# A change to a kernel

A Trainium2 kernel in raw Bass. Each change is traced through the code before it is run; then its result is given, and at the end why.

## The inputs

From the reference program:

~~~python
D_MODEL = 1024
BATCH = 1
SEQ = 512
DEPTH = 2
GRID_W = 64
CTX_LEN = 256
HEAD_DIM = 64
FOURIER_WIDTH = D_MODEL // 2
FOURIER_GROUPS = 4
FOURIER_GROUP_DIM = FOURIER_WIDTH // FOURIER_GROUPS
SWA_Q_HEADS = (D_MODEL // 2) // HEAD_DIM
SWA_KV_HEADS = SWA_Q_HEADS // 4
SWA_WINDOW = 128
SWA_BLOCK = 128
NA_HEADS = D_MODEL // HEAD_DIM
NA_ROWS_MAX = 8
NA_COLS = 16
N_EXPERTS = 16
EXPERT_FF = D_MODEL
EC_CAPACITY_FACTOR = 2
ROPE_BASE = 10000.0
EPS = 1e-6
N_EVEN = (DEPTH + 1) // 2
N_ODD = DEPTH // 2
EVEN_IN_WIDTH = FOURIER_WIDTH + (SWA_Q_HEADS + 2 * SWA_KV_HEADS) * HEAD_DIM
EVEN_OUT_WIDTH = FOURIER_WIDTH + SWA_Q_HEADS * HEAD_DIM
ODD_WIDTH = NA_HEADS * HEAD_DIM
kernel_name = 'hybrid_fourier_swa_natten_ecmoe_dit'
_drawn_inputs = setup_inputs
def setup_inputs(seed: int = 0) -> dict:
    key = jax.random.key(seed)
    ks = jax.random.split(key, 24)
    D = D_MODEL
    def nrm(k, shape, s):
        return jax.random.normal(k, shape, jnp.float32) * s
    return {
        'x': nrm(ks[0], (BATCH, SEQ, D), 1.0),
        'c': nrm(ks[1], (BATCH, D), 1.0),
        'ctx': nrm(ks[2], (BATCH, CTX_LEN, D), 1.0),
        'c_ctx': nrm(ks[3], (D,), 1.0),
        'ada_w': nrm(ks[4], (DEPTH, D, 6 * D), 0.5 * D ** -0.5),
        'ada_b': nrm(ks[5], (DEPTH, 6 * D), 0.02),
        'norm1_g': 1.0 + nrm(ks[6], (DEPTH, D), 0.05),
        'norm2_g': 1.0 + nrm(ks[7], (DEPTH, D), 0.05),
        'router_w': nrm(ks[8], (DEPTH, D, N_EXPERTS), D ** -0.5),
        'exp_w_gate': nrm(ks[9], (DEPTH, N_EXPERTS, D, EXPERT_FF), D ** -0.5),
        'exp_w_up': nrm(ks[10], (DEPTH, N_EXPERTS, D, EXPERT_FF), D ** -0.5),
        'exp_w_down': nrm(ks[11], (DEPTH, N_EXPERTS, EXPERT_FF, D), EXPERT_FF ** -0.5),
        'ev_w_in': nrm(ks[12], (N_EVEN, D, EVEN_IN_WIDTH), D ** -0.5),
        'ev_w_out': nrm(ks[13], (N_EVEN, EVEN_OUT_WIDTH, D), EVEN_OUT_WIDTH ** -0.5),
        'ev_q_gain': 1.0 + nrm(ks[14], (N_EVEN, HEAD_DIM), 0.05),
        'ev_k_gain': 1.0 + nrm(ks[15], (N_EVEN, HEAD_DIM), 0.05),
        'ev_sink': nrm(ks[16], (N_EVEN, SWA_Q_HEADS), 1.0),
        'od_w_in': nrm(ks[17], (N_ODD, D, 3 * ODD_WIDTH), D ** -0.5),
        'od_w_out': nrm(ks[18], (N_ODD, ODD_WIDTH, D), ODD_WIDTH ** -0.5),
        'od_q_gain': 1.0 + nrm(ks[19], (N_ODD, HEAD_DIM), 0.05),
        'od_k_gain': 1.0 + nrm(ks[20], (N_ODD, HEAD_DIM), 0.05),
        'od_rpb': nrm(ks[21], (N_ODD, NA_HEADS, 2 * NA_ROWS_MAX - 1, 2 * NA_COLS - 1), 0.1),
    }
def setup_inputs(seed=0):
    import zlib
    import numpy as np
    out = dict(_drawn_inputs(seed))
    spreads = {}
    factors = {'ada_b': 3.022,
     'norm1_g': 5.443,
     'norm2_g': 3.651,
     'ev_q_gain': 8.0,
     'ev_k_gain': 8.0,
     'ev_sink': 8.0,
     'od_q_gain': 8.0,
     'od_k_gain': 8.0,
     'od_rpb': 8.0}
    for name, (base, spread) in spreads.items():
        noise = np.random.default_rng([zlib.crc32(name.encode()), seed]).standard_normal(out[name].shape)
        drawn = base * np.exp(spread * noise) if base else spread * noise
        out[name] = jnp.asarray(drawn.astype(out[name].dtype))
    for name, factor in factors.items():
        out[name] = (out[name] * factor).astype(out[name].dtype)
    return out
~~~

## The kernel

This version passes the check below. Parts that the changes do not touch are left out, as marked.

~~~python
from contextlib import ExitStack
import numpy as np
import concourse.bass as bass
from concourse import mybir
F32 = mybir.dt.float32
BF16 = mybir.dt.bfloat16
U32 = mybir.dt.uint32
ACT = mybir.ActivationFunctionType
ALU = mybir.AluOpType
AX = mybir.AxisListType
P = 128
D = 1024
# ... lines 13 to 30 left out
EXPERTS = 16
CAPX, CAPC = 2 * SEQ // EXPERTS, 2 * CTX // EXPERTS
# ... lines 33 to 49 left out
def program(nc, x, c, ctx, c_ctx, ada_w, ada_b, norm1_g, norm2_g, router_w, exp_w_gate, exp_w_up,
# ... lines 51 to 54 left out
    with stack:
        def sb(name, shape, dt=F32):
            return stack.enter_context(nc.sbuf_tensor(name, shape, dt))
        sems = {}
        def sem(name):
            if name not in sems:
                sems[name] = nc.alloc_semaphore(name=name)
            return sems[name]
        def view(t, col, *dims, p=0, n=P):
            row = t.shape[1] if len(t.shape) == 2 else int(np.prod(t.shape[1:]))
            return bass.AP(t, p * row + col, [[row, n], *[list(d) for d in dims]])
        resid = sb("resid", [P, TT * D])
        ring = sb("ring", [P, SLOTS * SLOT])
        arena = sb("arena", [P, ARENA])
        ident = sb("ident", [P, P])
        ident16 = sb("ident16", [P, P], BF16)
        swa_mask = sb("swa_mask", [P, 2 * P], BF16)
        router = sb("router", [P, KT * EXPERTS])
        small = sb("small", [P, 432])
        offs = sb("offs", [P, 2 * (EXPERTS + 1)], U32)
# ... lines 75 to 179 left out
        def norm_stage(layer, which, tiles, prefetch=None):
# ... lines 181 to 192 left out
            with nc.Block() as block:
                @block.sync
                def _(sp):
# ... lines 196 to 199 left out
                    if which == 2:
                        sp.dma_start(view(router, 0, (EXPERTS, KT), (1, EXPERTS)),
# ... lines 202 to 212 left out
                def _(act):
# ... lines 214 to 238 left out
                    if which == 2:
                        act.wait_ge(sem("lg_shift" + n), 1)
                        nc.scalar.activation(view(small, LG, (1, tiles * EXPERTS)), view(small, LG, (1, tiles * EXPERTS)),
                                             ACT.Exp).then_inc(sem("lg_exp" + n), 1)
                @block.vector
                def _(dve):
# ... lines 245 to 265 left out
                    if which == 2:
                        lg = view(small, LG, (EXPERTS, tiles), (1, EXPERTS))
                        mx = view(small, MISC, (1, tiles))
                        dve.wait_ge(sem("lg_ps" + n), 1)
                        nc.vector.tensor_reduce(mx, bank(4, 0, (EXPERTS, tiles), (1, EXPERTS)), AX.X, ALU.max
                                                ).then_inc(sem("lg_step" + n), 1)
                        dve.wait_ge(sem("lg_step" + n), 1)
                        nc.vector.tensor_tensor(lg, bank(4, 0, (EXPERTS, tiles), (1, EXPERTS)),
                                                view(small, MISC, (1, tiles), (0, EXPERTS)), ALU.subtract
# ... lines 275 to 282 left out
                        nc.vector.tensor_tensor(lg, lg, view(small, MISC + 16, (1, tiles), (0, EXPERTS)), ALU.mult
# ... lines 284 to 287 left out
                        nc.vector.tensor_copy(view(arena, AFF_T, (1, tiles * P), n=EXPERTS),
                                              bank(5, 0, (1, tiles * P), n=EXPERTS)).then_inc(sem("affT" + n), 1)
                @block.tensor
                def _(pe):
# ... lines 292 to 301 left out
                    if which == 2:
                        pe.wait_ge(sem("rt_in" + n), 16)
                        for t in range(tiles):
                            pe.wait_ge(sem("hT_out" + n), t + 1)
                            for k in range(KT):
                                last = nc.tensor.matmul(bank(4, t * EXPERTS, (1, EXPERTS)),
                                                        view(arena, HT_AT + k * width + t * P, (1, P)),
                                                        view(router, k * EXPERTS, (1, EXPERTS)),
# ... lines 310 to 312 left out
                        for t in range(tiles):
                            last = nc.tensor.transpose(bank(5, t * P, (1, P), n=EXPERTS),
                                                       view(small, LG + t * EXPERTS, (1, EXPERTS)), ident[:, :])
                        last.then_inc(sem("affT_ps" + n), 1)
        def job_stage(n, jobs, waits, prefetch=None, vector_first=None):
# ... lines 318 to 772 left out
        def top_k(layer):
            n = f"t{layer}"
            streams = [(0, SEQ, CAPX)] + ([(SEQ, CTX, CAPC)] if layer == 0 else [])
            with nc.Block() as block:
# ... lines 777 to 779 left out
                                 ).then_inc(sem("iota_in" + n), 16)
                    sp.wait_ge(sem("iota_in" + n), 16)
                @block.vector
                def _(dve):
                    step = [0]
                    def stepped(ins):
                        step[0] += 1
                        ins.then_inc(sem("tk" + n), 1)
                        dve.wait_ge(sem("tk" + n), step[0])
                    E = EXPERTS
                    stepped(nc.vector.memset(view(arena, MT, (1, 768), n=E), 0.0))
                    for s, (t0, w, cap) in enumerate(streams):
                        aff = view(arena, AFFW + t0, (1, w), n=E)
                        reps = P // cap
                        for r in range(cap // 8):
                            val = view(arena, IDX + s * 64 + r * 8, (1, 8), n=E)
                            idx = view(arena, IDX + 192 + s * 64 + r * 8, (1, 8), n=E)
                            stepped(nc.vector.max(val, aff))
                            stepped(nc.vector.max_index(idx.bitcast(U32), val, aff))
                            stepped(nc.vector.match_replace(aff, val, aff, -1.0))
                        raw = view(arena, IDX + 192 + s * 64, (1, cap), n=E)
                        num = view(arena, IDX + 320, (1, cap), n=E)
                        stepped(nc.vector.tensor_copy(num, raw.bitcast(U32)))
                        val = view(arena, IDX + s * 64, (1, cap), n=E)
                        for q in range(reps):
                            stepped(nc.vector.tensor_copy(view(arena, MT + s * P + q * cap, (1, cap), n=E), num))
                            stepped(nc.vector.tensor_copy(view(arena, MT + (2 + s) * P + q * cap, (1, cap), n=E), val))
                            stepped(nc.vector.tensor_scalar(view(arena, MT + (4 + s) * P + q * cap, (1, cap), n=E),
                                                            num, float(reps), float(q), ALU.mult, ALU.add))
                    dve.wait_ge(sem("mt_ps" + n), 1)
                    stepped(nc.vector.tensor_copy(view(arena, META, (4, E), (1, 4)),
                                                  bank(0, 0, (1, E), (E, 4))))
                    stepped(nc.vector.tensor_copy(view(arena, META + 4 * E, (1, 4)), view(arena, META + 4 * E - 4, (1, 4))))
                    stepped(nc.vector.tensor_copy(view(offs, 0, (2, E), (1, 2)), bank(0, 4 * E, (1, E), (E, 2))))
                    stepped(nc.vector.tensor_copy(view(offs, 2 * E, (1, 2)), view(offs, 2 * E - 2, (1, 2))))
                @block.tensor
                def _(pe):
                    n_steps = 1 + sum(3 * (cap // 8) + 1 + 3 * (P // cap) for _, _, cap in streams)
                    pe.wait_ge(sem("tk" + n), n_steps)
                    for j in range(6):
                        last = nc.tensor.transpose(bank(0, j * EXPERTS, (1, EXPERTS)),
                                                   view(arena, MT + j * P, (1, P), n=EXPERTS),
                                                   ident[0:EXPERTS, 0:EXPERTS])
                    last.then_inc(sem("mt_ps" + n), 1)
        WCH = SLOTS // 2
        def expert_src(layer, e, ch):
            w = (exp_w_gate, exp_w_up, exp_w_down)[ch // 4]
            r0 = (ch % 4) * 2 * P
            if isinstance(e, int):
                return w[layer, e, r0:r0 + 2 * P, :].rearrange("(k p) n -> p k n", p=P)
            return w[layer, bass.ds(e, 1), r0:r0 + 2 * P, :].rearrange("e (k p) n -> p (e k) n", p=P)
        def ring_chunk(ch):
            return view(ring, ch * 2 * SLOT, (SLOT, 2), (1, SLOT))
        def load_first(layer, chunks):
            def go(sp):
                for ch in chunks:
                    sp.dma_start(ring_chunk(ch), expert_src(layer, 0, ch)).then_inc(sem(f"w{layer}_{ch}"), 16)
            return go
        def mixture(layer, early):
            n = f"m{layer}"
            has_c = layer == 0
            NC = 2 if has_c else 1
            SA = XT + (CT if has_c else 0)
            def buf(at, par, s):
                return view(arena, at + par * 768 + (512 if s else 0), (1, 256 if s else 512))
            def cur(par, what):
                return view(arena, CUR + par * 4 + what, (1, 1))
            with nc.Block() as block:
                @block.sync
                def _(sp):
                    for ch in range(WCH):
                        if ch not in early:
                            sp.dma_start(ring_chunk(ch), expert_src(layer, 0, ch)).then_inc(sem(f"w{layer}_{ch}"), 16)
                    with nc.sync.Fori(0, EXPERTS - 1) as i:
                        for ch in range(WCH):
                            if ch in (7, 11):
                                used, freed = sem(("gu_ps" if ch == 7 else "y_ps") + n), i + 1
                            else:
                                used, freed = sem("w_used" + n), i * 10 + (ch + 1 if ch < 7 else ch)
                            freed = nc.sync.snap(freed)
# ... lines 860 to 882 stand in the diff
                        for j in range(4):
                            last = nc.tensor.transpose(bank(7, j * P, (1, P)), view(arena, GX + par * 768 + j * P, (1, P)),
                                                       ident[:, :])
                        if has_c:
                            for j in range(2):
                                last = nc.tensor.transpose(bank(2, j * P, (1, P)),
                                                           view(arena, GX + par * 768 + 512 + j * P, (1, P)), ident[:, :])
                        last.then_inc(sem("xs_ps" + n), 1)
                    def xs(par, k):
                        return view(arena, XS + par * 768 + (k % 4) * P + (k // 4) * 64, (1, 64))
                    def xsc(par, k):
                        return view(arena, XS + par * 768 + 512 + (k % 2) * P + (k // 2) * 32, (1, 32))
                    def hx(k):
                        return view(arena, HXT + (k % 4) * P + (k // 4) * 64, (1, 64))
                    def hc(k):
                        return view(arena, HXT + 512 + (k % 2) * P + (k // 2) * 32, (1, 32))
                    def dense(ch, k, lx, lc, bx, bc, cc):
                        w0 = (ch * 2 + k % 2) * SLOT
                        for half in range(2):
                            last = nc.tensor.matmul(bank(bx, 0, (1, 512), p=64 * half, n=64), lx,
                                                    view(ring, w0 + half * 512, (1, 512)),
                                                    start=(k == 0), stop=(k == KT - 1))
                        if has_c:
                            for q in range(4):
                                last = nc.tensor.matmul(bank(bc, cc, (1, 256), p=32 * q, n=32), lc,
                                                        view(ring, w0 + q * 256, (1, 256)),
                                                        start=(k == 0), stop=(k == KT - 1))
                        return last
                    def scatter(e1, par):
                        pe.wait_ge(sem("s_ready" + n), e1)
                        pe.wait_ge(sem("y_out" + n), e1)
                        for tt in range(XT):
                            if tt >= 2:
                                pe.wait_ge(sem("sc_add" + n), (e1 - 1) * SA + (tt - 1))
                            for half in range(2):
                                last = nc.tensor.matmul(
                                    bank(3 + 2 * (tt % 2) + half),
                                    view(arena, SX + par * 768 + tt * P, (1, P), p=64 * half, n=64),
                                    view(arena, YB + par * 768, (1, 512), p=64 * half, n=64), start=True, stop=True)
                            last.then_inc(sem("sc_ps" + n), 1)
                        if has_c:
                            for tt in range(CT):
                                pe.wait_ge(sem("sc_add" + n), (e1 - 1) * SA + (4 + tt))
                                for q in range(4):
                                    last = nc.tensor.matmul(
                                        bank(3 + q, 0, (1, 256)),
                                        view(arena, SX + par * 768 + 512 + tt * P, (1, P), p=32 * q, n=32),
                                        view(arena, YB + par * 768 + 512, (1, 256), p=32 * q, n=32),
                                        start=True, stop=True)
                                last.then_inc(sem("sc_ps" + n), 1)
                    pe.wait_ge(sem("gx" + n), 16)
                    if has_c:
                        pe.wait_ge(sem("gc" + n), 16)
                    turn(0)
                    with nc.tensor.Fori(0, EXPERTS // 2) as i:
                        for par in range(2):
                            e = i * 2 + par
                            pe.wait_ge(sem("xs_out" + n), e * NC + NC)
                            for m in range(2):
                                for ch in range(4 * m, 4 * m + 4):
                                    pe.wait_ge(sem(f"w{layer}_{ch}"), e * 16 + 16)
                                    for k in (2 * (ch % 4), 2 * (ch % 4) + 1):
                                        last = dense(ch, k, xs(par, k), xsc(par, k), m, 2, 256 * m)
                                    if ch < 7:
                                        last.then_inc(sem("w_used" + n), 1)
                            last.then_inc(sem("gu_ps" + n), 1)
                            scatter(e + 1, 1 - par)
                            pe.wait_ge(sem("h_ready" + n), e * NC + NC)
                            for j in range(4):
                                last = nc.tensor.transpose(bank(0, j * P, (1, P)), view(arena, HU + j * P, (1, P)),
                                                           ident[:, :])
                            if has_c:
                                for j in range(2):
                                    last = nc.tensor.transpose(bank(1, j * P, (1, P)),
                                                               view(arena, HU + 512 + j * P, (1, P)), ident[:, :])
                            last.then_inc(sem("hT_ps" + n), 1)
                            pe.wait_ge(sem("gx" + n), e * 16 + 32)
                            if has_c:
                                pe.wait_ge(sem("gc" + n), e * 16 + 32)
                            turn(1 - par)
                            pe.wait_ge(sem("hT_out" + n), e * NC + NC)
                            pe.wait_ge(sem("sc_add" + n), e * SA + SA)
                            for ch in range(8, 12):
                                pe.wait_ge(sem(f"w{layer}_{ch}"), e * 16 + 16)
                                for k in (2 * (ch % 4), 2 * (ch % 4) + 1):
                                    last = dense(ch, k, hx(k), hc(k), 3, 4, 0)
                                if ch < 11:
                                    last.then_inc(sem("w_used" + n), 1)
                            last.then_inc(sem("y_ps" + n), 1)
                    scatter(EXPERTS + 1, 1)
                @block.scalar
                def _(act):
                    def xs_out(par, e1):
                        act.wait_ge(sem("xs_ps" + n), e1)
                        nc.scalar.activation(buf(XS, par, 0), bank(7), ACT.Copy).then_inc(sem("xs_out" + n), 1)
                        if has_c:
                            nc.scalar.activation(buf(XS, par, 1), bank(2, 0, (1, 256)), ACT.Copy
                                                 ).then_inc(sem("xs_out" + n), 1)
                    xs_out(0, 1)
                    with nc.scalar.Fori(0, EXPERTS // 2) as i:
                        for par in range(2):
                            e = i * 2 + par
                            act.wait_ge(sem("gu_ps" + n), e + 1)
                            nc.scalar.activation(view(arena, SU, (1, 512)), bank(0), ACT.Silu).then_inc(sem("silu" + n), 1)
                            if has_c:
                                nc.scalar.activation(view(arena, SU + 512, (1, 256)), bank(2, 0, (1, 256)), ACT.Silu
                                                     ).then_inc(sem("silu" + n), 1)
                            act.wait_ge(sem("hT_ps" + n), e + 1)
                            nc.scalar.activation(view(arena, HXT, (1, 512)), bank(0), ACT.Copy).then_inc(sem("hT_out" + n), 1)
                            if has_c:
                                nc.scalar.activation(view(arena, HXT + 512, (1, 256)), bank(1, 0, (1, 256)), ACT.Copy
                                                     ).then_inc(sem("hT_out" + n), 1)
                            xs_out(1 - par, e + 2)
                            act.wait_ge(sem("y_ps" + n), e + 1)
                            last = nc.scalar.activation(buf(YB, par, 0), bank(3), ACT.Copy, scale=cur(par, 2))
                            if has_c:
                                last = nc.scalar.activation(buf(YB, par, 1), bank(4, 0, (1, 256)), ACT.Copy,
                                                            scale=cur(par, 3))
                            last.then_inc(sem("y_out" + n), 1)
                @block.vector
                def _(dve):
# ... lines 1004 to 1011 stand in the diff
                            a = view(arena, ACC_AT + tt * D, (512, 2), (1, 512))
                            nc.vector.tensor_tensor(a, a, bank(3 + 2 * (tt % 2), 0, (512, 2), (1, 512)), ALU.add
                                                    ).then_inc(sem("sc_add" + n), 1)
                        if has_c:
                            for tt in range(CT):
                                dve.wait_ge(sem("sc_ps" + n), (e1 - 1) * SA + (XT + tt + 1))
                                a = view(arena, ACC_AT + (XT + tt) * D, (256, 4), (1, 256))
                                nc.vector.tensor_tensor(a, a, bank(3, 0, (512, 4), (1, 256)), ALU.add
                                                        ).then_inc(sem("sc_add" + n), 1)
                    nc.vector.memset(view(arena, SX + 768, (1, 768)), 0.0)
                    nc.vector.memset(view(arena, YB + 768, (1, 768)), 0.0).then_inc(sem("y_out" + n), 1)
                    nc.vector.memset(view(arena, ACC_AT, (1, 6144)), 0.0).then_inc(sem("s_ready" + n), 1)
                    dve.wait_ge(sem("s_ready" + n), 1)
                    meta(0, 0)
                    with nc.vector.Fori(0, EXPERTS // 2) as i:
                        for par in range(2):
                            e = i * 2 + par
                            dve.wait_ge(sem("cur" + n), e + 1)
                            for s in range(NC):
                                last = nc.vector.tensor_scalar(buf(SX, par, s), view(arena, IOTA, (1, 256 if s else 512)),
                                                               cur(par, s), None, ALU.is_equal)
                            last.then_inc(sem("s_ready" + n), 1)
                            dve.wait_ge(sem("silu" + n), e * NC + 1)
                            meta(nc.vector.snap(e + 1), 1 - par)
                            nc.vector.tensor_tensor(view(arena, HU, (1, 512)), view(arena, SU, (1, 512)), bank(1), ALU.mult
                                                    ).then_inc(sem("h_ready" + n), 1)
                            if has_c:
                                dve.wait_ge(sem("silu" + n), e * NC + 2)
                                nc.vector.tensor_tensor(view(arena, HU + 512, (1, 256)), view(arena, SU + 512, (1, 256)),
# ... lines 1041 to 1047 stand in the diff
            with nc.Block() as block:
                @block.sync
                def _(sp):
                    for s in range(2 if tiles == TT else 1):
                        sp.dma_start(view(arena, 16384 + s * D, (1, D)), mod_row(layer, s, G2)
                                     ).then_inc(sem("g_in" + n), 16)
                    if prefetch:
                        prefetch(sp)
                    if layer == 1:
                        for t in range(XT):
                            sp.wait_ge(sem("added" + n), t + 1)
                            sp.dma_start(out[0, t * P:(t + 1) * P, :], view(resid, t * D, (1, D))
                                         ).then_inc(sem("out_done"), 16)
                        sp.wait_ge(sem("out_done"), 16 * XT)
                @block.vector
                def _(dve):
                    dve.wait_ge(sem("g_in" + n), 32 if tiles == TT else 16)
                    for t in range(tiles):
                        a = view(arena, ACC_AT + t * D, (1, D))
                        nc.vector.tensor_tensor(a, a, view(arena, 16384 + (0 if t < XT else D), (1, D)), ALU.mult
                                                ).then_inc(sem("gated" + n), 1)
                        dve.wait_ge(sem("gated" + n), t + 1)
                        r = view(resid, t * D, (1, D))
                        nc.vector.tensor_tensor(r, r, a, ALU.add).then_inc(sem("added" + n), 1)
        def load_odd(sp):
            for cb in range(6):
                for k4 in range(2):
                    sp.dma_start(view(ring, cb * 4 * SLOT + k4 * 2048, (512, 4), (1, 512)),
                                 od_w_in[0, k4 * 512:(k4 + 1) * 512, cb * 512:(cb + 1) * 512]
                                 .rearrange("(k p) n -> p k n", p=P)).then_inc(sem(f"odin{cb}"), 16)
        def odd_in_proj():
            W1 = 832
            qk_jobs = [(cb, t) for cb in range(4) for t in range(XT if cb < 2 else TT)]
            v_jobs = [(cb, t) for cb in (4, 5) for t in range(TT)]
            jobs = qk_jobs + v_jobs
            NQ = len(qk_jobs)
            def hT_cols(cb, t):
                if t >= XT:
                    return 576 + (t - XT) * P
                return t * P if cb < 2 else t * P + 64
            def tm(j):
                return view(arena, TM1_AT + (j % 4) * 512, (HD, 8), (1, HD))
            def tmf(j):
                return view(arena, TM1_AT + (j % 4) * 512, (1, 512))
            RS = SOFT
            GQ = 0
            with nc.Block() as block:
                @block.sync
                def _(sp):
                    for s, g in enumerate((od_q_gain, od_k_gain)):
                        sp.dma_start(view(small, MISC + s * HD, (1, HD)), g[0].partition_broadcast(P)
                                     ).then_inc(sem("odgain_in"), 16)
                    sp.wait_ge(sem("od_ps"), 2 * XT + TT)
                    sp.dma_start(view(ring, 6 * SLOT, (1, 768)), na_mask_in).then_inc(sem("na_mask_in"), 16)
                    sp.wait_ge(sem("od_ps"), NQ)
                    for k in range(KT):
                        sp.dma_start(view(ring, (8 + k) * SLOT, (1, D)), od_w_out[0, k * P:(k + 1) * P, :]
                                     ).then_inc(sem("odout_in"), 16)
                @block.tensor
                def _(pe):
                    def project(j):
                        cb, t = jobs[j]
                        pe.wait_ge(sem(f"odin{cb}"), 32)
                        if j >= 4:
                            if j - 4 < NQ:
                                pe.wait_ge(sem("tm_in"), j - 3)
                            else:
                                pe.wait_ge(sem("v_out"), j - 4 - NQ + 1)
                        for k in range(KT):
                            last = nc.tensor.matmul(bank(j % 4), view(arena, HT_AT + k * W1 + hT_cols(cb, t), (1, P)),
                                                    view(ring, cb * 4 * SLOT + k * 512, (1, 512)),
                                                    start=(k == 0), stop=(k == KT - 1))
                        last.then_inc(sem("od_ps"), 1)
                    def turn(j):
                        pe.wait_ge(sem("qk_ready"), j + 1)
                        if j >= 2:
                            pe.wait_ge(sem("odT_out"), j - 1)
                        for i in range(4):
                            last = nc.tensor.transpose(bank(4 + j % 2, i * P, (1, P)),
                                                       view(arena, TM1_AT + (j % 4) * 512 + i * P, (1, P)), ident[:, :])
# ... lines 1128 to 1219 left out
        if taps:
            named = {"resid": resid, "arena": arena, "ring": ring, "small": small, "mods": mods, "h2x": h2x, "offs": offs}
# ... lines 1222 to 1229 left out
def shape_constants():
# ... lines 1231 to 1235 left out
    a = np.concatenate([row[:, None] * inv, col[:, None] * inv], axis=-1)
    co, si = np.cos(a).astype(np.float32), np.sin(a).astype(np.float32)
    rope = np.concatenate([co, co, -si, si], axis=1).astype(np.float32)
# ... lines 1239 to 1241 left out
    swa = np.concatenate([np.where(j >= i, 0.0, -1e30), np.where(j <= i, 0.0, -1e30)], axis=1).astype(bf16)
# ... lines 1243 to 1252 left out
def layout(inputs):
# ... lines 1254 to 1258 left out
    flat = np.concatenate([wide.reshape(NH, -1), np.zeros((NH, RPB_PAD), rpb.dtype)], axis=1)
    p = np.arange(P)
    start = (7 - (p // 8) % 8) * RPB_PAD + 15 - (8 * (p // 64) + p % 8)
    a["rpb_pad"] = np.stack([flat[:, s:s + 8 * RPB_PAD] for s in start], axis=1)
# ... lines 1263 to 1281 left out
~~~

## The check

Each version is built for the chip and then run in the instruction-level simulator with its race detector on. The run must end, and the outputs must be finite and agree with the reference within bounds. A version can fail by a data race, a semaphore race, a deadlock, NaN or inf, wrong values, a read of memory that it has not written, or a refusal by the build. The simulator fills memory that was never written with NaN and refuses most reads of bytes that still belong to an earlier tile. The race detector takes semaphore waits and drains, with what follows from them, as order. Queue order serves between TensorE's matmuls and transposes, except in the row-tile case below; on another engine it does not order a compute instruction's write after an earlier compute instruction's read, whatever the distance. It also counts as data races, when nothing orders them, two engines on one PSUM bank and 32-partition quadrant, reads included; two matmuls from different row tiles of one tiling mode into one bank and quadrant; and two Pool instructions in which different Q7 cores both read or both write the same 16 partitions, the cores being counted from each operand's start partition. A wait on an engine's compute instruction covers its earlier compute instructions. Most reads of SBUF or PSUM bytes last written under another tensor's name are refused, padding included.

## Change 1, to the kernel above

~~~diff
--- before.py
+++ after.py
@@ -860,23 +860,21 @@
                             src = expert_src(layer, nc.sync.snap(i + 1), ch)
                             sp.wait_ge(used, freed)
                             sp.dma_start(ring_chunk(ch), src).then_inc(sem(f"w{layer}_{ch}"), 16)
-                def gather(pool, par):
-                    off = view(offs_cur, par * 2, (1, 1))
+                def gather(e):
+                    par = e % 2
+                    off = view(offs, e * 2, (1, 1))
                     nc.gpsimd.indirect_dma_start(buf(GX, par, 0), None, h2x.rearrange("t (h d) -> (t h) d", h=2),
                                                  bass.IndirectOffsetOnAxis(ap=off, axis=0)).then_inc(sem("gx" + n), 16)
                     if has_c:
-                        off = view(offs_cur, par * 2 + 1, (1, 1))
+                        off = view(offs, e * 2 + 1, (1, 1))
                         nc.gpsimd.indirect_dma_start(buf(GX, par, 1), None, h2c.rearrange("t (q d) -> (t q) d", q=4),
                                                      bass.IndirectOffsetOnAxis(ap=off, axis=0)).then_inc(sem("gc" + n), 16)
                 @block.gpsimd
                 def _(pool):
-                    pool.wait_ge(sem("meta" + n), 1)
-                    gather(pool, 0)
-                    with nc.gpsimd.Fori(0, EXPERTS // 2) as i:
-                        for par in range(2):
-                            pool.wait_ge(sem("s_ready" + n), 1)
-                            pool.wait_ge(sem("meta" + n), i * 2 + (par + 2))
-                            gather(pool, 1 - par)
+                    for e in range(EXPERTS + 1):
+                        if e >= 2:
+                            pool.wait_ge(sem("xs_ps" + n), e - 1)
+                        gather(e)
                 @block.tensor
                 def _(pe):
                     def turn(par):
@@ -1004,8 +1002,6 @@
                     def meta(e, par):
                         nc.vector.tensor_copy(view(arena, CUR + par * 4, (1, 4)), arena[:, bass.ds(e * 4 + META, 4)]
                                               ).then_inc(sem("cur" + n), 1)
-                        nc.vector.tensor_copy(offs_cur[:, par * 2:par * 2 + 2], offs[:, bass.ds(e * 2, 2)]
-                                              ).then_inc(sem("meta" + n), 1)
                     def adds(e1):
                         for tt in range(XT):
                             dve.wait_ge(sem("sc_ps" + n), (e1 - 1) * SA + (tt + 1))
@@ -1041,7 +1037,6 @@
                                                         bank(2, 256, (1, 256)), ALU.mult).then_inc(sem("h_ready" + n), 1)
                             adds(e + 1)
                     adds(EXPERTS + 1)
-        offs_cur = sb("offs_cur", [P, 4], U32)
         def ffn_residual(layer, prefetch=None):
             n = f"f{layer}"
             tiles = TT if layer == 0 else XT
~~~

### Trace

1. The diff in order.
 - Hunk 1: `gather(pool, par)` becomes `gather(e)`. Its offsets come from `offs` at columns `e * 2` and `e * 2 + 1`, not `offs_cur`. Targets stay `buf(GX, par, ·)` and semaphores stay `gx`, `gc`.
 - Hunk 1, Pool program: the `Fori` and the waits on `meta` and `s_ready` go. A Python loop of 17 gathers comes, with a wait `xs_ps >= e - 1` from e = 2.
 - Hunk 2: `meta` on DVE loses the copy into `offs_cur` and its increment of `meta`.
 - Hunk 3: the `offs_cur` tensor goes.

2. Bounds and writers of `offs`. The tensor is `[P, 2 * (EXPERTS + 1)]`, 34 columns of U32. The last trip, e = 16, reads columns 32 and, in layer 0, 33. In `top_k`, `view(offs, 0, (2, E), (1, 2))` fills columns 0 to 31 and `view(offs, 2 * E, (1, 2))` fills 32 and 33. All bytes are written under the name `offs` on all 128 partitions. The offset is a `[128, 1]` SBUF view of the same dtype as before, so it stays legal for the indirect DMA on Pool.

3. Is Pool's read of `offs` ordered after DVE's writes in `top_k`? Those writes go through `stepped`, so DVE waits for each one inside its block, and Pool reads in a later `nc.Block()`. Within the printed code, `top_k` has SP load `IOTA` and wait `iota_in`, while DVE in `mixture` reads `view(arena, IOTA, ...)` with no wait on `iota_in`. The passing kernel therefore needs the block boundary as an order between engines, and `offs` leans on the same boundary. The stages between the two blocks, if any, are not printed; nothing shown contradicts this.

4. Do the removed waits leave anything uncovered? `s_ready >= 1` made Pool follow the initial memsets, which write SX, YB and ACC_AT, not GX by name. `meta` protected `offs_cur`, which is gone. No printed line waits on `meta` any more. `cur` is still incremented by the surviving copy, once for `meta(0, 0)` and once per trip, so `cur >= e + 1` is still met.
 For CUR itself: `meta(e + 1, 1 - par)` overwrites what ACT read as `scale=cur(...)` in trip e - 1, and DVE first waits `silu >= e * NC + 1`, an ACT instruction later than that read. This order does not depend on the removed copy.

5. Reuse of GX. `turn` increments `xs_ps` once, so the turn for expert k brings it to k + 1. gather(2) overwrites GX parity 0, read by turn 0; it waits `xs_ps >= 1`. gather(9) overwrites parity 1, read by turn 7; it waits 8. gather(16) overwrites parity 0, read by turn 14; it waits 15. In layer 0 the increment sits on the last of the six transposes, and the wait covers the earlier ones. The write-after-read is closed by `pool.wait_ge(sem("xs_ps" + n), e - 1)`.

6. Can it deadlock? Turn 0 needs `gx >= 16` and turn e + 1 needs `gx >= e * 16 + 32`. Seventeen gathers give 272; at e = 15 PE asks for 272. Pool's waits, at most 15, are behind turns that need only earlier gathers. No cycle.

7. Does `gx` still say which gather landed? Trip e = 0 on Pool issues gather(0), and e = 1 issues gather(1) with no wait between them. Both add 16 to `gx`, and in layer 0 both pairs add to `gc` likewise. PE then executes `pe.wait_ge(sem("gx" + n), 16)` and reads GX parity 0.
 Under the Trainium skill's page on DMA, a DMA's 16 is sixteen separate +1s from engines that finish independently; two DMAs in flight on one semaphore can let such a wait pass before the first has landed. Ten increments of gather(0) plus six of gather(1) make 16.

8. Was it so before the change? Old gather(1) waited `meta >= 2`. That second increment came in trip 0 of DVE after `silu >= 1`, which follows `gu_ps`, which follows `xs_out`, which follows turn 0, behind `gx >= 16`. So the old program had one gather in flight on `gx`, and the removed wait was what kept that.

9. Does it recur or end? A middle trip: gather(9) is issued once `xs_ps >= 8`, when turn 7 is done. Turn 8 waits `gx >= 144`, its complement being gathers 0 to 8. gather(8) was released at `xs_ps >= 7` and may still be in flight, so gather(9) can supply part of the 144. Last: turn 15 waits 256 while gather(16), released by turn 14, may add. Only turn 16's wait for 272 is the full total. Layer 1 has the same on `gx` alone.

10. Does issue order on Pool rescue it? Both gathers sit on one queue, but the same skill page says two DMAs through the same engine are not ordered, and across the 16 engines nothing orders them. Bytes of GX parity 0 may then be read by `turn(0)` before they land: a data race that is the consequence of the ambiguous wait.

11. Weighing. Bounds, GX reuse, CUR, totals and the `offs` read close. The fault is the first wait on `gx`, already at value 16 in layer 0, which increments from gather(0) and gather(1) can jointly meet. The detector meets the unordered increments against that wait whatever the timing. The unprotected GX read is second and may be named instead; wrong values would need an unlucky schedule. The forecast is a semaphore race on `gx` (or `gc`).

Verdict before the run: it fails with a semaphore race (chance of passing: 8 in 100).

### Result

The version failed with a semaphore race.

~~~text
SemaphoreRace: PE (I-3363) waits for semaphore $197 gxm0 >= 16, which can be met by Pool (I-3245) (incremented it to 16) and also by Pool (I-3251) (incremented it to 32): on hardware the wait may pass after either.
~~~

## Trying a fix

Steps 7 to 9 found it: I-3363 is the PE wait `gxm0 >= 16`, and Pool's I-3245 (to 16) and I-3251 (to 32) are gathers 0 and 1. `gcm0` shares the slip. Each gather has to follow its predecessor's full count, as `meta` once ensured.

~~~diff
--- before.py
+++ after.py
@@ -875,4 +875,8 @@
                         if e >= 2:
                             pool.wait_ge(sem("xs_ps" + n), e - 1)
+                        if e >= 1:
+                            pool.wait_ge(sem("gx" + n), e * 16)
+                            if has_c:
+                                pool.wait_ge(sem("gc" + n), e * 16)
                         gather(e)
                 @block.tensor
~~~

Gather e now issues only after gathers 0 to e - 1 have given `gx`, and in layer 0 `gc`, their `e * 16`. Its increments therefore follow all those that PE's wait for `e * 16` counts. Pool waits only on gathers already issued, so no cycle arises, and no semaphore is added. `xs_ps` still guards GX. The remaining risk is a hidden order that the removed `meta` wait carried; `h_ready`, `cur` and `s_ready` appear to cover the printed uses. Chance of passing: 91 in 100.

The patched version passed the check.

The pass confirms the diagnosis and that holding each gather behind its predecessor's full count closes the race; the patched version was not run on a chip. The patch cures the fault and keeps the change, but gives up having the gathers of two trips in flight. The forecast's "Pool waits only on gathers already issued" is too narrow: Pool also waits on `xs_ps`, for turns that, of the gathers, need only earlier ones. The `gc` wait was not tested alone.

## Why change 1 failed

Rule, from the Trainium skill's page on DMA: a DMA's 16 is made of separate +1s from engines that finish independently, so two DMAs in flight on one semaphore can jointly satisfy a wait meant for the first alone. Before the change, Pool's wait on `meta` held each next gather behind the turn that consumed the last one.

A run on a chip can go wrong too: the skill page reports stale reads in one trn2 test program from exactly this sharing.

The trace in hindsight. The forecast was right. Step 7 decided it, with step 8 naming the removed `meta` wait that had protected the count. The numbers recount: 17 gathers give 272, turn 8 waits 144, turn 15 waits 256, and gathers 2, 9 and 16 wait for 1, 8 and 15.

Step 3 rested partly on left-out lines: the printed tail shows only `iota_in`, not that its DMA fills `IOTA`. The unprotected GX read of steps 10 and 11 follows from the same wait, and the patched version does not have it. The pass of the patched version also settles the `offs` read of step 3, the GX reuse of step 5 and the cycle question of step 6, as far as the check goes.

To carry over. When a change lets a queue issue DMAs further ahead, check for each wait on a completion semaphore that every DMA whose increments the wait does not count is still held behind that wait, or behind the full count of the DMAs that it does count; a guard against overwriting the buffer two gathers later does not ensure this.
